# A change to a kernel

A Trainium2 kernel in Tile for eight cores. Each change is traced through the code before it is run; then its result is given, and at the end why.

## The inputs

From the reference program:

~~~python
D_MODEL = 1024
BATCH = 1
SEQ = 2048
DEPTH = 1
CHUNK = 64
SB_BLOCK = 128
EPS = 1e-6
DN_HEADS = 4
DN_DK = 128
DN_DV = 128
DN_CONV = 4
SB_HEADS = 8
SB_DH = 64
DN_WIDTH = DN_HEADS * DN_DV
SB_WIDTH = SB_HEADS * SB_DH
N_BRANCH = 2
A_QKV1 = 2 * DN_HEADS * DN_DK + DN_WIDTH
A_Z1 = A_QKV1 + DN_WIDTH
A_B1 = A_Z1 + DN_HEADS
A_A1 = A_B1 + DN_HEADS
B_QKV1 = A_A1 + 3 * SB_WIDTH
B_Z1 = B_QKV1 + SB_WIDTH
G1 = B_Z1 + N_BRANCH * D_MODEL
PROJ_WIDTH = G1
kernel_name = 'hybrid_deltanet_stickbreaking_gated_merge'
_drawn_inputs = setup_float32
def setup_float32(seed: int = 0) -> dict:
    key = jax.random.key(0)
    ks = jax.random.split(key, 14)
    f32 = jnp.float32
    nl = DEPTH
    nrm = jax.random.normal
    x = nrm(ks[0], (BATCH, SEQ, D_MODEL), f32)
    norm_gain = 1.0 + 0.02 * nrm(ks[1], (nl, D_MODEL), f32)
    w_in = nrm(ks[2], (nl, D_MODEL, PROJ_WIDTH), f32) * D_MODEL ** -0.5
    b_gate = 0.02 * nrm(ks[3], (nl, N_BRANCH * D_MODEL), f32)
    conv_w = nrm(ks[4], (nl, DN_CONV, A_QKV1), f32) * DN_CONV ** -0.5
    a_log = jnp.log(jax.random.uniform(ks[5], (nl, DN_HEADS), f32, minval=1.0, maxval=16.0))
    dt = jnp.exp(jax.random.uniform(ks[6], (nl, DN_HEADS), f32,
                                    minval=math.log(1e-3), maxval=math.log(1e-1)))
    dt_bias = dt + jnp.log(-jnp.expm1(-dt))
    dn_out_gain = 1.0 + 0.02 * nrm(ks[7], (nl, DN_DV), f32)
    sb_q_gain = 1.0 + 0.02 * nrm(ks[8], (nl, SB_DH), f32)
    sb_k_gain = 1.0 + 0.02 * nrm(ks[9], (nl, SB_DH), f32)
    w_up_a = nrm(ks[10], (nl, DN_WIDTH, D_MODEL), f32) * DN_WIDTH ** -0.5
    w_up_b = nrm(ks[11], (nl, SB_WIDTH, D_MODEL), f32) * SB_WIDTH ** -0.5
    w_out = nrm(ks[12], (nl, D_MODEL, D_MODEL), f32) * D_MODEL ** -0.5
    return {'x': x, 'norm_gain': norm_gain, 'w_in': w_in, 'b_gate': b_gate, 'conv_w': conv_w,
            'a_log': a_log, 'dt_bias': dt_bias, 'dn_out_gain': dn_out_gain,
            'sb_q_gain': sb_q_gain, 'sb_k_gain': sb_k_gain, 'w_up_a': w_up_a,
            'w_up_b': w_up_b, 'w_out': w_out}
def setup_float32(seed=0):
    import zlib
    import numpy as np
    out = dict(_drawn_inputs(seed))
    spreads = {}
    factors = {'norm_gain': 4.413,
     'b_gate': 8.0,
     'a_log': 2.764,
     'dn_out_gain': 8.0,
     'sb_q_gain': 8.0,
     'sb_k_gain': 8.0}
    for name, (base, spread) in spreads.items():
        noise = np.random.default_rng([zlib.crc32(name.encode()), seed]).standard_normal(out[name].shape)
        drawn = base * np.exp(spread * noise) if base else spread * noise
        out[name] = __import__('jax').numpy.asarray(drawn.astype(out[name].dtype))
    for name, factor in factors.items():
        out[name] = (out[name] * factor).astype(out[name].dtype)
    return out
def setup_inputs():
    return {k: jnp.asarray(v).astype(jnp.bfloat16) for k, v in setup_float32(0).items()}
~~~

## The kernel

This version passes the check below. Parts that the changes do not touch are left out, as marked.

~~~python
import numpy as np
import ml_dtypes
import concourse.bass as bass
from concourse import mybir
BF = mybir.dt.bfloat16
F32 = mybir.dt.float32
A = mybir.ActivationFunctionType
OP = mybir.AluOpType
AX = mybir.AxisListType
GROUPS = [list(range(8))]
S, D = 2048, 1024
NT = 8
CB = 2056
CG = 4104
def input_shard_spec():
    return {"x": (None, ("core_a", "core_b", "hbm"), None)}
def _constants():
    i = np.arange(128)
    r, c = i[:, None], i[None, :]
    cols = {}
    cols["ident"] = (r == c)
    cols["suf"] = (r >= c)
# ... lines 23 to 41 left out
def kernel(tc, ins, outs):
    nc = tc.nc
    PSUM = bass.MemoryType.PSUM
    x, w_in = ins["x"], ins["w_in"]
    out = outs[0]
    pid = nc.partition_id()
    hd = pid // 2
# ... lines 49 to 54 left out
    with contextlib.ExitStack() as es:
        P = es.enter_context(tc.tile_pool(name="big", bufs=1))
        W = es.enter_context(tc.tile_pool(name="work", bufs=2))
        PG = es.enter_context(tc.tile_pool(name="pg", bufs=3, space=PSUM))
        PB = es.enter_context(tc.tile_pool(name="pb", bufs=2, space=PSUM))
        PA = es.enter_context(tc.tile_pool(name="pa", bufs=2, space=PSUM))
        PT = es.enter_context(tc.tile_pool(name="pt", bufs=1, space=PSUM))
        early = contextlib.ExitStack()
        E = early.enter_context(tc.tile_pool(name="early", bufs=1))
        late = []
        EARLY = {"u", "wgT", "wgR", "wsT", "wsR", "dg", "prm", "tbb", "sqn", "actqk", "kbt", "dec", "qn"}
        LATE = {"rb", "oas", "wfin"}
        def t1(shape, dt, name):
            pool = E if name in EARLY else late[0] if name in LATE else P
            return pool.tile(shape, dt, name=name)
        def g3():
            return PG.tile([128, 4, 128], F32, name="g3", tag="pg")
        xs = t1([128, 2, D], BF, "xs")
# ... lines 73 to 76 left out
        C = {k: cbt[:, o:o + n] for k, (o, n) in off.items()}
        ident = C["ident"]
        W2 = w_in[0]
        def wcols(start, n):
            return W2[:, bass.ds(start, n)].rearrange("(k p) c -> p k c", p=128)
        ng8 = t1([8, 128], BF, "ng8")
# ... lines 83 to 85 left out
        sf = t1([128, 1], F32, "sf")
# ... lines 87 to 106 left out
        man = contextlib.ExitStack()
        man.enter_context(tc.manual_schedule(engines={mybir.EngineType.Activation}))
# ... lines 109 to 112 left out
        mh = t1([128, 4], F32, "mh")
        nc.vector.memset(mh[:], -0.5)
        xT = [t1([128, 8, 128], BF, "xT%d" % t) for t in range(2)]
        xn = E.tile([128, 2, D], BF, name="xn", tag="e4")
# ... lines 117 to 119 left out
        ppn = PA.tile([128, 8], BF, name="ppn", tag="pa")
# ... lines 121 to 123 left out
        for t in range(2):
# ... lines 125 to 128 left out
            pt = PG.tile([128, 8, 128], BF, name="ptr", tag="pg")
# ... lines 130 to 132 left out
        xa = [P.tile([128, 8, 8, 128], BF, name="xa%d" % t, tag="xa%d" % t) for t in range(2)]
        with tc.collective(replica_groups=GROUPS, shared_outs=[xa[0][:], xa[1][:]], sems=2) as cc:
            incs = [cc.remote_dma_broadcast_einops(xa[t][:], xT[t][:], remote_sem=cc.sems[t], repeat="R p k f -> S p R k f") for t in range(2)]
            for t in range(2):
                cc.wait_inc(cc.sems[t], incs[t], acquire=[xa[t][:]])
        ppf = PA.tile([128, 128], BF, name="ppf", tag="pa")
        nc.tensor.transpose(ppf[:], prm[:], ident)
        nc.vector.tensor_copy(pf[:, 8:37], ppf[:, 8:37])
        def held(dst, src):
            one = dst
            while len(one.shape) > 2:
                one = one[:, 0]
            nc.gpsimd.tensor_copy(one[0:1, 0:1], xa[0][0:1, 0, 0, 0:1])
            nc.sync.dma_start(dst, src)
# ... lines 147 to 155 left out
        wgc = [P.tile([128, 8, 512], BF, name="wg%d" % c, tag="wg%d" % c) for c in range(4)]
# ... lines 157 to 164 left out
        for p in range(2):
            for b in range(3):
# ... lines 167 to 170 left out
                if p:
                    ph = PA.tile([128, 4], F32, name="ph", tag="pa")
# ... lines 173 to 178 left out
        cva = E.tile([128, 1024], F32, name="cva", tag="e4")
# ... lines 180 to 195 left out
        def norm(b, n):
            dst, on = ((qn, "o128"), (kn, "ones"))[b]
            sl = slice(512 * n, 512 * n + 512)
            pn = g3()
            nc.tensor.matmul(pn[:].rearrange("p a f -> p (a f)"), C[on], sqn[:, b, sl], start=True, stop=True)
            rr = W.tile([128, 512], F32, name="rr")
            nc.scalar.activation(rr[:], pn[:].rearrange("p a f -> p (a f)"), A.Ln, bias=epx[:, b:b + 1])
            nc.scalar.activation(rr[:], rr[:], A.Exp, scale=-0.5)
            nc.vector.tensor_tensor(dst[:, sl], actqk[:, b, sl], rr[:], OP.mult)
        norm(1, 0)
        norm(1, 1)
        zg = t1([128, NT, 128], BF, "zg")
        ba = t1([128, NT, 2], F32, "ba")
        for t0, n in ((0, 3), (3, 3), (6, 2)):
            pz = PB.tile([128, 3, 136], F32, name="pz", tag="pb")
            for j in range(n):
                t = t0 + j
                for k in range(8):
                    nc.tensor.matmul(pz[:, j, :], xa[t % 2][:, bass.ds(s4 + t // 2, 1), k, :].rearrange("p o f -> p (o f)"), wgR[:, k, :], start=(k == 0), stop=(k == 7))
            nc.vector.tensor_copy(ba[:, t0:t0 + n, 0:1], pz[:, 0:n, bass.ds(128 + hd, 1)])
            nc.vector.tensor_copy(ba[:, t0:t0 + n, 1:2], pz[:, 0:n, bass.ds(132 + hd, 1)])
            nc.vector.tensor_copy(zg[:, t0:t0 + n, :], pz[:, 0:n, 0:128])
        albf = t1([128, 2], F32, "albf")
        nc.vector.tensor_copy(albf[:], alb[:])
        negA = t1([128, 1], F32, "negA")
# ... lines 221 to 223 left out
        gx = t1([128, 2, NT], F32, "gx")
        beta = t1([128, NT], F32, "beta")
        nc.vector.tensor_scalar(gx[:, 0, :], ba[:, :, 1], albf[:, 1:2], None, OP.add)
        nc.vector.tensor_scalar_mul(gx[:, 1, :], gx[:, 0, :], -1.0)
        nc.vector.tensor_tensor(gx[:, 1, :], gx[:, 0, :], gx[:, 1, :], OP.min)
        nc.scalar.activation(gx[:, 1, :], gx[:, 1, :], A.Exp)
        nc.scalar.activation(gx[:, 1, :], gx[:, 1, :], A.Ln, bias=1.0)
        nc.vector.scalar_tensor_tensor(gg[:], gx[:, 0, :], 0.0, gx[:, 1, :], OP.max, OP.add)
        nc.vector.tensor_scalar_mul(gg[:], gg[:], negA[:, 0:1])
# ... lines 233 to 235 left out
        pgc = PA.tile([128, 3, NT], F32, name="pgc", tag="pa")
# ... lines 237 to 243 left out
        bge = t1([128, NT], F32, "bge")
        nc.vector.tensor_tensor(bge[:], beta[:], egs[:, 0, :], OP.mult)
        tgf = E.tile([128, NT, 128], F32, name="tgf", tag="e4")
        tbb = t1([128, NT, 128], BF, "tbb")
        b8 = [128, NT, 128]
        nc.vector.tensor_tensor(tgf[:], triF.unsqueeze(1).to_broadcast(b8), gg[:].unsqueeze(2).to_broadcast(b8), OP.mult)
        nc.vector.tensor_tensor(tbb[:], ident.unsqueeze(1).to_broadcast(b8), beta[:].unsqueeze(2).to_broadcast(b8), OP.mult)
        egl = []
        dec = t1([128, NT, 128], BF, "dec")
        qd = t1([128, 1024], BF, "qd")
        kbt = t1([128, 1024], BF, "kbt")
        for n in range(2):
            sl = slice(512 * n, 512 * n + 512)
            pg = g3()
            nc.tensor.matmul(pg[:], onesF, tgf[:, 4 * n:4 * n + 4, :], start=True, stop=True)
            pb = g3()
            nc.tensor.matmul(pb[:], C["ones"], tbb[:, 4 * n:4 * n + 4, :], start=True, stop=True)
            nc.vector.tensor_tensor(kbt[:, sl], kn[:, sl], pb[:].rearrange("p a b -> p (a b)"), OP.mult)
            dm = W.tile([128, 4, 128], F32, name="dm", bufs=1)
            for j in range(4):
                t = 4 * n + j
                nc.vector.scalar_tensor_tensor(dm[:, j, :], pg[:, j, :], ngc[:, t:t + 1], C["neg"], OP.add, OP.add)
            nc.scalar.activation(dec[:, 4 * n:4 * n + 4, :], dm[:], A.Exp)
            eg = W.tile([128, 512], BF, name="eg")
            nc.scalar.activation(eg[:], pg[:].rearrange("p a b -> p (a b)"), A.Exp)
            egl.append(eg)
        MT = t1([128, NT, 128], BF, "MT")
        QK = t1([128, NT, 128], BF, "QK")
        Xc = P.tile([128, NT, 128], BF, name="Xc", tag="Xc")
        Yc = t1([128, NT, 128], BF, "Yc")
        def bc(m):
            return m.unsqueeze(1).to_broadcast([128, 4, 128])
        for n in range(2):
            tl = slice(4 * n, 4 * n + 4)
            pk = g3()
            for j in range(4):
                sl = slice(128 * (4 * n + j), 128 * (4 * n + j) + 128)
                nc.tensor.matmul(pk[:, j, :], kn[:, sl], kbt[:, sl], start=True, stop=True)
            nc.vector.tensor_tensor(MT[:, tl, :], pk[:], dec[:, tl, :], OP.mult)
            c0 = W.tile([128, 4, 128], BF, name="cl%d" % n, bufs=3)
            nc.vector.tensor_tensor(c0[:], MT[:, tl, :], bc(C["m0"]), OP.mult)
            nc.vector.tensor_tensor(Yc[:, tl, :], bc(ident), c0[:], OP.subtract)
            px = PA.tile([128, 4, 128], BF, name="px", tag="pa")
            for j in range(4):
                nc.tensor.transpose(px[:, j, :], Yc[:, 4 * n + j, :], ident)
            nc.scalar.copy(Xc[:, tl, :], px[:])
        def qpart(n):
            tl = slice(4 * n, 4 * n + 4)
            norm(0, n)
            pq = g3()
            for j in range(4):
                sl = slice(128 * (4 * n + j), 128 * (4 * n + j) + 128)
                nc.tensor.matmul(pq[:, j, :], kn[:, sl], qn[:, sl], start=True, stop=True)
            nc.vector.tensor_tensor(QK[:, tl, :], pq[:], dec[:, tl, :], OP.mult)
            sl = slice(512 * n, 512 * n + 512)
            nc.gpsimd.tensor_tensor(qd[:, sl], qn[:, sl], egl[n][:], OP.mult)
        vz = t1([128, 16, 128], BF, "vz")
        def vproj(t0):
            pv = PB.tile([128, 4, 128], F32, name="pv", tag="pb")
            for j in range(4):
                t = t0 + j
                for k in range(8):
                    nc.tensor.matmul(pv[:, j, :], xa[t % 2][:, t // 2, k, :], wsR[:, k, :], start=(k == 0), stop=(k == 7))
            nc.vector.tensor_copy(vz[:, t0:t0 + 4, :], pv[:])
        qk = P.tile([128, S], BF, name="qk", tag="qk")
        kT = P.tile([64, S], BF, name="kT", tag="kT")
# ... lines 310 to 315 left out
        def qkproj(h, p):
            pq = PB.tile([128, 4, 128], F32, name="pq", tag="pb")
            for k in range(8):
                nc.tensor.matmul(pq[:], wsT[:, k, :], xa[p][:, 4 * h:4 * h + 4, k, :], start=(k == 0), stop=(k == 7))
            qr = qrs[h, p] = W.tile([128, 4, 128], F32, name="qr", bufs=4)
            nc.vector.tensor_copy(qr[:], pq[:])
        def qknorm(h, p):
            qr = qrs[h, p]
            sq = W.tile([128, 4, 128], BF, name="sqb")
            nc.scalar.activation(sq[:], qr[:], A.Square)
            pn = PA.tile([128, 4, 128], F32, name="pn", tag="pa")
            nc.tensor.matmul(pn[:], C["bd"], sq[:], start=True, stop=True)
            rr = W.tile([128, 4, 128], F32, name="rr")
            nc.scalar.activation(rr[:], pn[:], A.Ln, bias=epx[:, 1:2])
            nc.scalar.activation(rr[:], rr[:], A.Exp, scale=-0.5)
            dst = qkv[:, 4 * h:4 * h + 4, p, :]
            nc.vector.scalar_tensor_tensor(dst, qr[:], qks[:, 0:1], rr[:], OP.mult, OP.mult)
            nc.sync.dma_start(ktv[:, 4 * h:4 * h + 4, p, :], dst[64:128])
        vp = t1([128, 16, 64], BF, "vp")
        def shifted(ps, h, stop):
            v8 = vz[:, 8 * h:8 * h + 8, 0:64]
            nc.tensor.matmul(ps[:], C["sh"], v8, start=True, stop=False)
            lo = 1 if h == 0 else 0
            nc.tensor.matmul(ps[:, lo:8, :], C["sh0"], vz[:, 8 * h + lo - 1:8 * h + 7, 0:64], start=False, stop=stop)
        def diffs(h):
            pd = PB.tile([128, 8, 64], F32, name="pd", tag="pb")
            shifted(pd, h, True)
            nc.vector.tensor_tensor(vp[:, 8 * h:8 * h + 8, :], pd[:], vz[:, 8 * h:8 * h + 8, 0:64], OP.subtract)
        b4 = [128, 4, 128]
        def level(n, l):
            tl = slice(4 * n, 4 * n + 4)
            cl = W.tile(b4, BF, name="cl%d" % n, bufs=3)
            (nc.vector if l < 3 else nc.gpsimd).tensor_tensor(cl[:], MT[:, tl, :], bc(C["m%d" % l]), OP.mult)
            pT = g3()
            for j in range(4):
                nc.tensor.matmul(pT[:, j, :], cl[:, j, :], Xc[:, 4 * n + j, :], start=True, stop=True)
            IT = W.tile(b4, BF, name="IT%d" % n)
            nc.vector.tensor_tensor(IT[:], bc(ident), pT[:], OP.subtract)
            if l < 6:
                pX = g3()
                for j in range(4):
                    nc.tensor.matmul(pX[:, j, :], Yc[:, 4 * n + j, :], IT[:, j, :], start=True, stop=True)
            pY = g3()
            for j in range(4):
                nc.tensor.matmul(pY[:, j, :], IT[:, j, :], Yc[:, 4 * n + j, :], start=True, stop=True)
            if l < 6:
                nc.scalar.copy(Xc[:, tl, :], pX[:])
            nc.scalar.copy(Yc[:, tl, :], pY[:])
        def rows(n):
            tl = slice(4 * n, 4 * n + 4)
            pt = PA.tile([128, 4, 256], BF, name="ptk", tag="pa")
            for j in range(4):
                t = 4 * n + j
                sl = slice(128 * t, 128 * t + 128)
                nc.tensor.transpose(pt[:, j, 0:128], kn[:, sl], ident)
                nc.tensor.transpose(pt[:, j, 128:256], actv[:, sl], ident)
            nc.vector.tensor_tensor(kg[:, tl, 0:128], pt[:, :, 0:128], bge[:, tl].unsqueeze(2).to_broadcast(b4), OP.mult)
            nc.vector.tensor_tensor(kg[:, tl, 128:256], pt[:, :, 128:256], beta[:, tl].unsqueeze(2).to_broadcast(b4), OP.mult)
            nc.vector.tensor_tensor(kd[:, tl, :], pt[:, :, 0:128], egs[:, 2, tl].unsqueeze(2).to_broadcast(b4), OP.mult)
        def solve(n):
            tl = slice(4 * n, 4 * n + 4)
            for t in (4 * n, 4 * n + 2):
                pw = PG.tile([128, 2, 256], F32, name="pw", tag="pg")
                for j in range(2):
                    nc.tensor.matmul(pw[:, j, :], Yc[:, t + j, :], kg[:, t + j, :], start=True, stop=True)
                nc.scalar.copy(wu[:, t:t + 2, :], pw[:])
            p1 = g3()
            for j in range(4):
                nc.tensor.matmul(p1[:, j, :], wu[:, 4 * n + j, 0:128], kd[:, 4 * n + j, :], start=True, stop=True)
            for j in range(4):
                t = 4 * n + j
                nc.vector.scalar_tensor_tensor(AT[:, t, :], ident, egs[:, 1, t:t + 1], p1[:, j, :], OP.mult, OP.subtract)
            p2 = g3()
            for j in range(4):
                nc.tensor.matmul(p2[:, j, :], kd[:, 4 * n + j, :], wu[:, 4 * n + j, 128:256], start=True, stop=True)
            nc.scalar.copy(Bm[:, tl, :], p2[:])
        def wtr(n):
            tl = slice(4 * n, 4 * n + 4)
            p3 = g3()
            for j in range(4):
                nc.tensor.matmul(p3[:, j, :], kg[:, 4 * n + j, 0:128], Yc[:, 4 * n + j, :], start=True, stop=True)
            nc.scalar.copy(wT[:, tl, :], p3[:])
        def chain(St, first, ts):
            for t in ts:
                if first and t == 0:
                    nc.vector.tensor_copy(St[:, 1, :], Bm[:, 0, :])
                    continue
                if not first and t == NT - 1:
                    break
                pS = PA.tile([128, 128], F32, name="pS", tag="pa")
                nc.tensor.matmul(pS[:], AT[:, t, :], St[:, t, :], start=True, stop=True)
                nc.vector.tensor_tensor(St[:, t + 1, :], pS[:], Bm[:, t, :], OP.add)
        oacc = t1([128, 16, 64], F32, "oacc")
        def sb_z(k0):
            pz = PB.tile([128, 2, 256], F32, name="psz", tag="pb")
            for j in range(2):
                kb = k0 + j
                w = 256 if kb < 15 else 128
                nc.tensor.matmul(pz[:, j, 0:w], kT[:, 128 * kb:128 * kb + 128], qk[0:64, 128 * kb:128 * kb + w], start=True, stop=True)
            if k0 < 14:
                nc.scalar.activation(sp[:, k0:k0 + 2, :], pz[:], A.Softplus)
            else:
                nc.scalar.activation(sp[:, 14, :], pz[:, 0, :], A.Softplus)
                nc.scalar.activation(sp[:, 15, 0:128], pz[:, 1, 0:128], A.Softplus)
            k2 = C["kltq"].unsqueeze(1).to_broadcast([128, 2, 128])
            nc.gpsimd.tensor_tensor(sp[:, k0:k0 + 2, 0:128], sp[:, k0:k0 + 2, 0:128], k2, OP.mult)
        def sb_f(k0):
            pe = PB.tile([128, 2, 256], F32, name="pe", tag="pb")
            if k0 < 14:
                nc.tensor.matmul(pe[:], C["suf"], sp[:, k0:k0 + 2, :], start=True, stop=False)
                nc.tensor.matmul(pe[:, :, 128:256], C["ones"], sp[:, k0 + 1:k0 + 3, 0:128], start=False, stop=True)
                nc.scalar.activation(Fm[:, k0:k0 + 2, :], pe[:], A.Exp, scale=-1.0)
            else:
                nc.tensor.matmul(pe[:, 0, :], C["suf"], sp[:, 14, :], start=True, stop=False)
                nc.tensor.matmul(pe[:, 0, 128:256], C["ones"], sp[:, 15, 0:128], start=False, stop=True)
                nc.tensor.matmul(pe[:, 1, 0:128], C["suf"], sp[:, 15, 0:128], start=True, stop=True)
                nc.scalar.activation(Fm[:, 14, :], pe[:, 0, :], A.Exp, scale=-1.0)
                nc.scalar.activation(Fm[:, 15, 0:128], pe[:, 1, 0:128], A.Exp, scale=-1.0)
            k2 = C["kltq"].unsqueeze(1).to_broadcast([128, 2, 128])
            nc.vector.tensor_tensor(Fm[:, k0:k0 + 2, 0:128], Fm[:, k0:k0 + 2, 0:128], k2, OP.mult)
        def sb_av(h):
            po = PB.tile([128, 8, 64], F32, name="po", tag="pb")
            shifted(po, h, False)
            for j in range(8):
                b = 8 * h + j
                if b:
                    nc.tensor.matmul(po[:, j, :], Fm[:, b - 1, 128:256], vp[:, b - 1, :], start=False, stop=False)
                nc.tensor.matmul(po[:, j, :], Fm[:, b, 0:128], vp[:, b, :], start=False, stop=(j == 7))
            nc.vector.tensor_copy(oacc[:, 8 * h:8 * h + 8, :], po[:])
        gt = t1([128, 16, 256], BF, "gt")
        hbg = t1([128, 17], F32, "hbg")
        pgt = PT.tile([128, 2, 256], F32, name="pgt")
        def gate(m):
            pg = pgt[:, m % 2, :]
            for t in range(2):
                for k in range(8):
                    nc.tensor.matmul(pg[:, 128 * t:128 * t + 128], wgc[m // 4][:, k, 128 * (m % 4):128 * (m % 4) + 128], xT[t][:, k, :], start=(k == 0), stop=(k == 7))
            nc.scalar.activation(gt[:, m, :], pg, A.Tanh, bias=hbg[:, m:m + 1], scale=0.5)
        qkproj(0, 0)
        qkproj(0, 1)
        level(0, 1)
        level(1, 1)
        qkproj(1, 0)
        qkproj(1, 1)
        qknorm(0, 0)
        qknorm(0, 1)
        level(0, 2)
        level(1, 2)
        qknorm(1, 0)
        qknorm(1, 1)
        level(0, 3)
        level(1, 3)
        for t0 in range(0, 16, 4):
            vproj(t0)
        qpart(0)
        qpart(1)
        diffs(0)
        diffs(1)
        early.close()
        late.append(es.enter_context(tc.tile_pool(name="late", bufs=1, reuse_waits="tile")))
        wfin = t1([128, 16, D], BF, "wfin")
        wua, wub, wo = wfin[:, 0:4, :], wfin[:, 4:8, :], wfin[:, 8:16, :]
        for w, nm in ((wub, "w_up_b"), (wua, "w_up_a"), (wo, "w_out")):
            nc.sync.dma_start(w, ins[nm][0].rearrange("(k p) c -> p k c", p=128))
        x1 = P.tile([128, 8, 1024], BF, name="x1", tag="xa1")
        kg = x1[:, 0:2, :].rearrange("p a (t f) -> p (a t) f", f=256)
        wu = x1[:, 2:4, :].rearrange("p a (t f) -> p (a t) f", f=256)
        kd, wT, AT, Bm = (x1[:, i, :].rearrange("p (t f) -> p t f", f=128) for i in range(4, 8))
        spF = P.tile([128, 2, 16, 256], BF, name="spF", tag="xa0")
        sp, Fm = spF[:, 0], spF[:, 1]
        rows(0)
        rows(1)
        sb_z(0)
        sb_z(2)
        level(0, 4)
        level(1, 4)
        sb_z(4)
        sb_z(6)
        sb_z(8)
        level(0, 5)
        level(1, 5)
        sb_z(10)
        sb_z(12)
        sb_z(14)
        man.close()
        nc.vector.tensor_copy(hbg[0:1, :], sp[0:1, 15, 0:17])
        nc.vector.tensor_scalar_mul(hbg[:, 0:16], bgf, 0.5)
        nc.vector.memset(hbg[:, 16:17], 0.0)
        level(0, 6)
        level(1, 6)
        for k0 in range(0, 16, 2):
            sb_f(k0)
        S1 = t1([128, NT + 1, 128], BF, "S1")
        solve(0)
        chain(S1, True, range(0, 4))
        solve(1)
        chain(S1, True, range(4, 8))
        wtr(0)
        wtr(1)
        Sg = t1([128, 8, 128], BF, "Sg")
        with tc.collective(replica_groups=GROUPS, shared_outs=[Sg[:]], sems=1) as cc:
            (recv,) = cc.sems
            inc = cc.remote_dma_broadcast_einops(Sg[:], S1[:, NT, :], remote_sem=recv, repeat="R p f -> S p R f")
            cc.wait_inc(recv, inc, acquire=[Sg[:]])
        sb_av(0)
        sb_av(1)
        zh = P.tile([128, 2, 16, 64], BF, name="zh", tag="Yz")
        zt, zu = zh[:, 0], zh[:, 1]
        nc.scalar.activation(zu, vz[:, :, 64:128], A.Tanh, scale=0.5, bias=hbg[:, 16:17])
        nc.vector.scalar_tensor_tensor(zt, zu, 1.0, vz[:, :, 64:128], OP.add, OP.mult)
        th = zh[:, 1].rearrange("p (t a) f -> p t (a f)", a=2)
        nc.scalar.activation(th, zg[:], A.Tanh, scale=0.5, bias=hbg[:, 16:17])
        nc.vector.scalar_tensor_tensor(zg[:], th, 1.0, zg[:], OP.add, OP.mult)
        nc.gpsimd.tensor_tensor(zg[:], zg[:], dng[:].unsqueeze(1).to_broadcast([128, NT, 128]), OP.mult)
        fm = t1([1, 1], F32, "fm")
        fi = t1([1, 1], mybir.dt.int32, "fi")
        nc.vector.tensor_reduce(fm[:], Fm[0:1, 1:15, 128:256], AX.XY, OP.max)
        nc.vector.tensor_scalar(fi[:], fm[:], 0.0, None, OP.is_gt)
        for m in range(8, 16):
            gate(m)
        ET = mybir.EngineType
        flag = nc.values_load(fi[0:1, 0:1], engines=[ET.PE, ET.Activation, ET.DVE], min_val=0, max_val=1)
        sFx = P.tile([128, 2, 16, 128], BF, name="sFx", tag="wg2")
        spx, Fx = sFx[:, 0], sFx[:, 1]
        with tc.If(flag > 0):
            for b in range(2, 16):
                for k0 in range(0, b - 1, 4):
                    n = min(4, b - 1 - k0)
                    pz = PB.tile([128, 4, 128], F32, name="pfz", tag="pb")
                    for j in range(n):
                        nc.tensor.matmul(pz[:, j, :], kT[:, 128 * (k0 + j):128 * (k0 + j) + 128], qk[0:64, 128 * b:128 * b + 128], start=True, stop=True)
                    nc.scalar.activation(spx[:, k0:k0 + n, :], pz[:, 0:n, :], A.Softplus)
                for k0 in range(0, b - 1, 4):
                    n = min(4, b - 1 - k0)
                    pe = PB.tile([128, 4, 128], F32, name="pfe", tag="pb")
                    nc.tensor.matmul(pe[:, 0:n, :], C["suf"], spx[:, k0:k0 + n, :], start=True, stop=True)
                    nc.scalar.activation(Fx[:, k0:k0 + n, :], pe[:, 0:n, :], A.Exp, scale=-1.0)
                pcar = PA.tile([128, 16], F32, name="pcar", tag="pa")
                for kb in range(b + 1):
                    st = spx[:, kb, :] if kb < b - 1 else sp[:, b - 1, 128:256] if kb == b - 1 else sp[:, b, 0:128]
                    nc.tensor.matmul(pcar[:], st, C["step"][:, 16 - kb:32 - kb], start=(kb == 0), stop=(kb == b))
                ce = W.tile([128, 16], F32, name="ce")
                nc.scalar.activation(ce[:], pcar[:], A.Exp, scale=-1.0)
                for k0 in range(0, b - 1, 8):
                    n = min(8, b - 1 - k0)
                    po = PB.tile([128, 8, 64], F32, name="pfo", tag="pb")
                    for j in range(n):
                        nc.tensor.matmul(po[:, j, :], Fx[:, k0 + j, :], vp[:, k0 + j, :], start=True, stop=True)
                    ow = W.tile([128, 8, 64], F32, name="ow", bufs=1)
                    nc.vector.tensor_tensor(ow[:, 0:n, :], po[:, 0:n, :], ce[:, k0:k0 + n].unsqueeze(2).to_broadcast([128, n, 64]), OP.mult)
                    orow = W.tile([128, 64], F32, name="orow", bufs=1)
                    nc.vector.tensor_reduce(orow[:], ow[:, 0:n, :].rearrange("p k d -> p d k"), AX.X, OP.add)
                    nc.vector.tensor_tensor(oacc[:, b, :], oacc[:, b, :], orow[:], OP.add)
        ob = P.tile([128, 16, 64], BF, name="ob", tag="kT")[:]
        nc.vector.scalar_tensor_tensor(ob, oacc[:], 0.5, zt, OP.mult, OP.mult)
        rb = t1([128, 8, 2, 64], BF, "rb")
        with tc.collective(replica_groups=GROUPS, shared_outs=[rb[:]], sems=1) as cc:
            i1 = cc.remote_dma_broadcast_einops(rb[:], ob, remote_sem=cc.sems[0], rearrange="R p (S t) f -> S p R t f", sizes={"S": 8, "t": 2})
            cc.wait_inc(cc.sems[0], i1, acquire=[rb[:]])
        S2 = P.tile([128, NT, 128], BF, name="S2", tag="Xc")
        nc.vector.tensor_scalar_mul(S2[:, 0, :], Sg[:, bass.ds(2 * hd, 1), :].rearrange("p o f -> p (o f)"), sf[:, 0:1])
        oas = t1([128, 16, 128], BF, "oas")
        ss = t1([128, NT], F32, "sso")
        ro = t1([128, NT], F32, "ro")
        def outp(n):
            tl = slice(4 * n, 4 * n + 4)
            pv = g3()
            for j in range(4):
                nc.tensor.matmul(pv[:, j, :], wT[:, 4 * n + j, :], S2[:, 4 * n + j, :], start=True, stop=True)
            vn = W.tile([128, 4, 128], BF, name="vn")
            nc.vector.tensor_tensor(vn[:], wu[:, tl, 128:256], pv[:], OP.subtract)
            po = g3()
            for j in range(4):
                t = 4 * n + j
                nc.tensor.matmul(po[:, j, :], qd[:, 128 * t:128 * t + 128], S2[:, t, :], start=True, stop=False)
                nc.tensor.matmul(po[:, j, :], QK[:, t, :], vn[:, j, :], start=False, stop=True)
            for j in range(4):
                jk = W.tile([128, 128], BF, name="jk")
                nc.scalar.activation(jk[:], po[:, j, :], A.Square, accum_out=ss[:, 4 * n + j:4 * n + j + 1])
            nc.vector.tensor_scalar(ss[:, tl], ss[:, tl], 4.0 / 128, 4e-6, OP.mult, OP.add)
            nc.gpsimd.tensor_tensor(ro[:, tl], ss[:, tl], mh[:], OP.pow)
            for j in range(4):
                t = 4 * n + j
                nc.vector.scalar_tensor_tensor(oas[:, t, :], po[:, j, :], ro[:, t:t + 1], zg[:, t, :], OP.mult, OP.mult)
            nc.scalar.copy(oas[:, 8 + 4 * n:12 + 4 * n, :], oas[:, tl, :])
        chain(S2, False, range(0, 3))
        outp(0)
        chain(S2, False, range(3, 8))
        outp(1)
        for m in range(8):
            gate(m)
        ra = P.tile([128, 8, 2, 128], BF, name="ra", tag="qk")
        with tc.collective(replica_groups=GROUPS, shared_outs=[ra[:]], sems=1) as cc:
            i0 = cc.remote_dma_broadcast_einops(ra[:], oas[:], remote_sem=cc.sems[0], rearrange="R p (S t) f -> S p R t f", sizes={"S": 8, "t": 2})
            cc.wait_inc(cc.sems[0], i0, acquire=[ra[:]])
        ro4 = P.tile([128, 4, 2, 4, 128], BF, name="ro4", tag="wg2")
        rbS = ro4[:, 0].rearrange("p t c (h f) -> p t (c h) f", h=2)
        nc.vector.tensor_copy(rbS, rb[:].rearrange("p h t f -> p t h f"))
        obT = ro4[:, 1]
        mbuf = P.tile([128, 2, 8, 128], F32, name="mbuf", tag="wg3")
        gtv = gt[:].rearrange("p m (t f) -> p t m f", t=2)
        for t in range(2):
            pt2 = PA.tile([128, 4, 128], BF, name="pto2", tag="pa")
            for c in range(4):
                nc.tensor.transpose(pt2[:, c, :], rbS[:, t, 2 * c:2 * c + 2, :].rearrange("p h f -> p (h f)"), ident)
            nc.vector.tensor_copy(obT[:, t], pt2[:])
            for m0 in (0, 4):
                pb = PB.tile([128, 4, 128], F32, name="pyb", tag="pb")
                for j in range(4):
                    m = m0 + j
                    for c in range(4):
                        nc.tensor.matmul(pb[:, j, :], wub[:, c, 128 * m:128 * m + 128], obT[:, t, c, :], start=(c == 0), stop=(c == 3))
                nc.vector.scalar_tensor_tensor(mbuf[:, t, m0:m0 + 4, :], gtv[:, t, 8 + m0:12 + m0, :], 1.0, pb[:], OP.add, OP.mult)
        rs = (pid // 4)
        raS = ro4[:, 2]
        ra5 = ra[:].rearrange("p (h s) t f -> p h s t f", s=2)
        oaT = ro4[:, 3]
        mg = P.tile([128, 2, 8, 128], BF, name="mg", tag="wg0")
        yo = [P.tile([128, D], BF, name="yo%d" % t, tag="yo%d" % t) for t in range(2)]
        ya = [P.tile([128, 8, D], BF, name="ya%d" % t, tag="xa%d" % t) for t in range(2)]
        for t in range(2):
            nc.vector.tensor_copy(raS[:, t], ra5[:, :, bass.ds(rs, 1), t, :].rearrange("p h o f -> p h (o f)"))
            pt = PA.tile([128, 4, 128], BF, name="pto", tag="pa")
            for c in range(4):
                nc.tensor.transpose(pt[:, c, :], raS[:, t, c, :], ident)
            nc.vector.tensor_copy(oaT[:, t], pt[:])
            for m0 in (0, 4):
                pa = PB.tile([128, 4, 128], F32, name="pya", tag="pb")
                for j in range(4):
                    m = m0 + j
                    for c in range(4):
                        nc.tensor.matmul(pa[:, j, :], wua[:, c, 128 * m:128 * m + 128], oaT[:, t, c, :], start=(c == 0), stop=(c == 3))
                ma = W.tile([128, 4, 128], F32, name="qr", bufs=4)
                nc.vector.scalar_tensor_tensor(ma[:], gtv[:, t, m0:m0 + 4, :], 1.0, pa[:], OP.add, OP.mult)
                nc.vector.tensor_tensor(mg[:, t, m0:m0 + 4, :], ma[:], mbuf[:, t, m0:m0 + 4, :], OP.add)
            for e in range(2):
                py = PG.tile([128, 512], F32, name="py", tag="pg")
                for m in range(8):
                    nc.tensor.matmul(py[:], mg[:, t, m, :], wo[:, m, 512 * e:512 * e + 512], start=(m == 0), stop=(m == 7))
                nc.vector.scalar_tensor_tensor(yo[t][:, 512 * e:512 * e + 512], py[:], 0.5, xs[:, t, 512 * e:512 * e + 512], OP.mult, OP.add)
        with tc.collective(replica_groups=GROUPS, shared_outs=[ya[0][:], ya[1][:]], sems=2) as cc:
            incs = [cc.remote_dma_broadcast_einops(ya[t][:], yo[t][:], remote_sem=cc.sems[t], repeat="R p d -> S p R d") for t in range(2)]
            for t in range(2):
                cc.wait_inc(cc.sems[t], incs[t], acquire=[ya[t][:]])
        ov = out[0].rearrange("(r t p) d -> t p r d", r=8, p=128)
        for t in range(2):
            nc.sync.dma_start(ov[t], ya[t][:])
~~~

## The check

Each version is built for the chip and then run in the instruction-level simulator with its race detector on. The run must end, and the outputs must be finite and agree with the reference within bounds. A version can fail by a data race, a semaphore race, a deadlock, NaN or inf, wrong values, a read of memory that it has not written, or a refusal by the build. The simulator fills memory that was never written with NaN and refuses most reads of bytes that still belong to an earlier tile. Tile gives a tile its slot at its first write; tiles of one tag take their slots in the order in which the code first writes them, while other ready work may be reordered; a deadlock over slots is found when the kernel is built. The race detector takes semaphore waits and drains, with what follows from them, as order. Queue order serves between TensorE's matmuls and transposes, except in the row-tile case below; on another engine it does not order a compute instruction's write after an earlier compute instruction's read, whatever the distance. It also counts as data races, when nothing orders them, two engines on one PSUM bank and 32-partition quadrant, reads included; two matmuls from different row tiles of one tiling mode into one bank and quadrant; and two Pool instructions in which different Q7 cores both read or both write the same 16 partitions, the cores being counted from each operand's start partition. A wait on an engine's compute instruction covers its earlier compute instructions. Most reads of SBUF or PSUM bytes last written under another tensor's name are refused, padding included.

## Change 1, to the kernel above

~~~diff
--- before.py
+++ after.py
@@ -2,6 +2,12 @@
 import ml_dtypes
 import concourse.bass as bass
 from concourse import mybir
+from concourse.libnrt import (
+    TRN2_NUM_CORES_PER_NODE as NODE,
+    PhysicalAddress,
+    get_dma_mask_from_physical,
+    logical_to_physical_core_id,
+)
 BF = mybir.dt.bfloat16
 F32 = mybir.dt.float32
 A = mybir.ActivationFunctionType
@@ -203,7 +209,6 @@
             nc.scalar.activation(rr[:], rr[:], A.Exp, scale=-0.5)
             nc.vector.tensor_tensor(dst[:, sl], actqk[:, b, sl], rr[:], OP.mult)
         norm(1, 0)
-        norm(1, 1)
         zg = t1([128, NT, 128], BF, "zg")
         ba = t1([128, NT, 2], F32, "ba")
         for t0, n in ((0, 3), (3, 3), (6, 2)):
@@ -214,7 +219,8 @@
                     nc.tensor.matmul(pz[:, j, :], xa[t % 2][:, bass.ds(s4 + t // 2, 1), k, :].rearrange("p o f -> p (o f)"), wgR[:, k, :], start=(k == 0), stop=(k == 7))
             nc.vector.tensor_copy(ba[:, t0:t0 + n, 0:1], pz[:, 0:n, bass.ds(128 + hd, 1)])
             nc.vector.tensor_copy(ba[:, t0:t0 + n, 1:2], pz[:, 0:n, bass.ds(132 + hd, 1)])
-            nc.vector.tensor_copy(zg[:, t0:t0 + n, :], pz[:, 0:n, 0:128])
+            nc.scalar.copy(zg[:, t0:t0 + n, :], pz[:, 0:n, 0:128])
+            norm(*((1, 1), (0, 0), (0, 1))[t0 // 3])
         albf = t1([128, 2], F32, "albf")
         nc.vector.tensor_copy(albf[:], alb[:])
         negA = t1([128, 1], F32, "negA")
@@ -247,12 +253,12 @@
         tbb = t1([128, NT, 128], BF, "tbb")
         b8 = [128, NT, 128]
         nc.vector.tensor_tensor(tgf[:], triF.unsqueeze(1).to_broadcast(b8), gg[:].unsqueeze(2).to_broadcast(b8), OP.mult)
-        nc.vector.tensor_tensor(tbb[:], ident.unsqueeze(1).to_broadcast(b8), beta[:].unsqueeze(2).to_broadcast(b8), OP.mult)
+        nc.gpsimd.tensor_tensor(tbb[:], ident.unsqueeze(1).to_broadcast(b8), beta[:].unsqueeze(2).to_broadcast(b8), OP.mult)
         egl = []
         dec = t1([128, NT, 128], BF, "dec")
         qd = t1([128, 1024], BF, "qd")
         kbt = t1([128, 1024], BF, "kbt")
-        for n in range(2):
+        def decay(n):
             sl = slice(512 * n, 512 * n + 512)
             pg = g3()
             nc.tensor.matmul(pg[:], onesF, tgf[:, 4 * n:4 * n + 4, :], start=True, stop=True)
@@ -273,7 +279,7 @@
         Yc = t1([128, NT, 128], BF, "Yc")
         def bc(m):
             return m.unsqueeze(1).to_broadcast([128, 4, 128])
-        for n in range(2):
+        def mstart(n):
             tl = slice(4 * n, 4 * n + 4)
             pk = g3()
             for j in range(4):
@@ -289,7 +295,6 @@
             nc.scalar.copy(Xc[:, tl, :], px[:])
         def qpart(n):
             tl = slice(4 * n, 4 * n + 4)
-            norm(0, n)
             pq = g3()
             for j in range(4):
                 sl = slice(128 * (4 * n + j), 128 * (4 * n + j) + 128)
@@ -445,30 +450,39 @@
         gt = t1([128, 16, 256], BF, "gt")
         hbg = t1([128, 17], F32, "hbg")
         pgt = PT.tile([128, 2, 256], F32, name="pgt")
+        def ghalf(m, t):
+            pg = pgt[:, m % 2, :]
+            for k in range(8):
+                nc.tensor.matmul(pg[:, 128 * t:128 * t + 128], wgc[m // 4][:, k, 128 * (m % 4):128 * (m % 4) + 128], xT[t][:, k, :], start=(k == 0), stop=(k == 7))
+            if t:
+                nc.scalar.activation(gt[:, m, :], pg, A.Tanh, bias=hbg[:, m:m + 1], scale=0.5)
         def gate(m):
-            pg = pgt[:, m % 2, :]
-            for t in range(2):
-                for k in range(8):
-                    nc.tensor.matmul(pg[:, 128 * t:128 * t + 128], wgc[m // 4][:, k, 128 * (m % 4):128 * (m % 4) + 128], xT[t][:, k, :], start=(k == 0), stop=(k == 7))
-            nc.scalar.activation(gt[:, m, :], pg, A.Tanh, bias=hbg[:, m:m + 1], scale=0.5)
+            ghalf(m, 0)
+            ghalf(m, 1)
         qkproj(0, 0)
+        qknorm(0, 0)
+        decay(0)
         qkproj(0, 1)
+        qknorm(0, 1)
+        decay(1)
+        qkproj(1, 0)
+        qknorm(1, 0)
+        mstart(0)
+        mstart(1)
         level(0, 1)
+        qkproj(1, 1)
+        qknorm(1, 1)
         level(1, 1)
-        qkproj(1, 0)
-        qkproj(1, 1)
-        qknorm(0, 0)
-        qknorm(0, 1)
+        vproj(0)
+        vproj(4)
         level(0, 2)
         level(1, 2)
-        qknorm(1, 0)
-        qknorm(1, 1)
+        qpart(0)
+        qpart(1)
+        vproj(8)
+        vproj(12)
         level(0, 3)
         level(1, 3)
-        for t0 in range(0, 16, 4):
-            vproj(t0)
-        qpart(0)
-        qpart(1)
         diffs(0)
         diffs(1)
         early.close()
@@ -483,33 +497,29 @@
         kd, wT, AT, Bm = (x1[:, i, :].rearrange("p (t f) -> p t f", f=128) for i in range(4, 8))
         spF = P.tile([128, 2, 16, 256], BF, name="spF", tag="xa0")
         sp, Fm = spF[:, 0], spF[:, 1]
-        rows(0)
-        rows(1)
-        sb_z(0)
-        sb_z(2)
+        for k0 in range(0, 8, 2):
+            sb_z(k0)
         level(0, 4)
-        level(1, 4)
-        sb_z(4)
-        sb_z(6)
-        sb_z(8)
-        level(0, 5)
-        level(1, 5)
-        sb_z(10)
-        sb_z(12)
-        sb_z(14)
+        for k0 in range(8, 16, 2):
+            sb_z(k0)
         man.close()
         nc.vector.tensor_copy(hbg[0:1, :], sp[0:1, 15, 0:17])
         nc.vector.tensor_scalar_mul(hbg[:, 0:16], bgf, 0.5)
         nc.vector.memset(hbg[:, 16:17], 0.0)
+        level(1, 4)
+        rows(0)
+        level(0, 5)
+        level(1, 5)
+        rows(1)
         level(0, 6)
         level(1, 6)
-        for k0 in range(0, 16, 2):
-            sb_f(k0)
         S1 = t1([128, NT + 1, 128], BF, "S1")
         solve(0)
         chain(S1, True, range(0, 4))
         solve(1)
         chain(S1, True, range(4, 8))
+        for k0 in range(0, 16, 2):
+            sb_f(k0)
         wtr(0)
         wtr(1)
         Sg = t1([128, 8, 128], BF, "Sg")
@@ -531,7 +541,7 @@
         fi = t1([1, 1], mybir.dt.int32, "fi")
         nc.vector.tensor_reduce(fm[:], Fm[0:1, 1:15, 128:256], AX.XY, OP.max)
         nc.vector.tensor_scalar(fi[:], fm[:], 0.0, None, OP.is_gt)
-        for m in range(8, 16):
+        for m in range(8, 8 + 5):
             gate(m)
         ET = mybir.EngineType
         flag = nc.values_load(fi[0:1, 0:1], engines=[ET.PE, ET.Activation, ET.DVE], min_val=0, max_val=1)
@@ -566,52 +576,83 @@
                     orow = W.tile([128, 64], F32, name="orow", bufs=1)
                     nc.vector.tensor_reduce(orow[:], ow[:, 0:n, :].rearrange("p k d -> p d k"), AX.X, OP.add)
                     nc.vector.tensor_tensor(oacc[:, b, :], oacc[:, b, :], orow[:], OP.add)
+        man = contextlib.ExitStack()
+        man.enter_context(tc.manual_schedule(engines={ET.PE, ET.DVE, ET.Activation}))
+        fill = [(m, t) for m in list(range(8 + 5, 16)) + list(range(8)) for t in range(2)]
+        def filler(n=1):
+            for _ in range(n):
+                if fill:
+                    ghalf(*fill.pop(0))
+        S2 = P.tile([128, NT, 128], BF, name="S2", tag="Xc")
+        oas = t1([128, 16, 128], BF, "oas")
+        ss = t1([128, NT], F32, "sso")
+        ro = t1([128, NT], F32, "ro")
         ob = P.tile([128, 16, 64], BF, name="ob", tag="kT")[:]
+        rb = t1([128, 8, 2, 64], BF, "rb")
+        ra = P.tile([128, 8, 2, 128], BF, name="ra", tag="qk")
+        vns, pos = {}, {}
+        def opv(n):
+            tl = slice(4 * n, 4 * n + 4)
+            pv = g3()
+            for j in range(4):
+                nc.tensor.matmul(pv[:, j, :], wT[:, 4 * n + j, :], S2[:, 4 * n + j, :], start=True, stop=True)
+            vn = vns[n] = W.tile([128, 4, 128], BF, name="vn")
+            nc.vector.tensor_tensor(vn[:], wu[:, tl, 128:256], pv[:], OP.subtract)
+        def opo(n):
+            po = pos[n] = g3()
+            for j in range(4):
+                t = 4 * n + j
+                nc.tensor.matmul(po[:, j, :], qd[:, 128 * t:128 * t + 128], S2[:, t, :], start=True, stop=False)
+                nc.tensor.matmul(po[:, j, :], QK[:, t, :], vns[n][:, j, :], start=False, stop=True)
+            for j in range(4):
+                jk = W.tile([128, 128], BF, name="jk")
+                nc.scalar.activation(jk[:], po[:, j, :], A.Square, accum_out=ss[:, 4 * n + j:4 * n + j + 1])
+        def oend(n):
+            po = pos[n]
+            tl = slice(4 * n, 4 * n + 4)
+            nc.vector.tensor_scalar(ss[:, tl], ss[:, tl], 4.0 / 128, 4e-6, OP.mult, OP.add)
+            nc.gpsimd.tensor_tensor(ro[:, tl], ss[:, tl], mh[:], OP.pow)
+            for j in range(4):
+                t = 4 * n + j
+                nc.vector.scalar_tensor_tensor(oas[:, t, :], po[:, j, :], ro[:, t:t + 1], zg[:, t, :], OP.mult, OP.mult)
+            nc.scalar.copy(oas[:, 8 + 4 * n:12 + 4 * n, :], oas[:, tl, :])
+        def step(t):
+            chain(S2, False, [t])
+        nc.vector.tensor_scalar_mul(S2[:, 0, :], Sg[:, bass.ds(2 * hd, 1), :].rearrange("p o f -> p (o f)"), sf[:, 0:1])
+        step(0)
+        filler()
+        step(1)
         nc.vector.scalar_tensor_tensor(ob, oacc[:], 0.5, zt, OP.mult, OP.mult)
-        rb = t1([128, 8, 2, 64], BF, "rb")
         with tc.collective(replica_groups=GROUPS, shared_outs=[rb[:]], sems=1) as cc:
             i1 = cc.remote_dma_broadcast_einops(rb[:], ob, remote_sem=cc.sems[0], rearrange="R p (S t) f -> S p R t f", sizes={"S": 8, "t": 2})
             cc.wait_inc(cc.sems[0], i1, acquire=[rb[:]])
-        S2 = P.tile([128, NT, 128], BF, name="S2", tag="Xc")
-        nc.vector.tensor_scalar_mul(S2[:, 0, :], Sg[:, bass.ds(2 * hd, 1), :].rearrange("p o f -> p (o f)"), sf[:, 0:1])
-        oas = t1([128, 16, 128], BF, "oas")
-        ss = t1([128, NT], F32, "sso")
-        ro = t1([128, NT], F32, "ro")
-        def outp(n):
-            tl = slice(4 * n, 4 * n + 4)
-            pv = g3()
-            for j in range(4):
-                nc.tensor.matmul(pv[:, j, :], wT[:, 4 * n + j, :], S2[:, 4 * n + j, :], start=True, stop=True)
-            vn = W.tile([128, 4, 128], BF, name="vn")
-            nc.vector.tensor_tensor(vn[:], wu[:, tl, 128:256], pv[:], OP.subtract)
-            po = g3()
-            for j in range(4):
-                t = 4 * n + j
-                nc.tensor.matmul(po[:, j, :], qd[:, 128 * t:128 * t + 128], S2[:, t, :], start=True, stop=False)
-                nc.tensor.matmul(po[:, j, :], QK[:, t, :], vn[:, j, :], start=False, stop=True)
-            for j in range(4):
-                jk = W.tile([128, 128], BF, name="jk")
-                nc.scalar.activation(jk[:], po[:, j, :], A.Square, accum_out=ss[:, 4 * n + j:4 * n + j + 1])
-            nc.vector.tensor_scalar(ss[:, tl], ss[:, tl], 4.0 / 128, 4e-6, OP.mult, OP.add)
-            nc.gpsimd.tensor_tensor(ro[:, tl], ss[:, tl], mh[:], OP.pow)
-            for j in range(4):
-                t = 4 * n + j
-                nc.vector.scalar_tensor_tensor(oas[:, t, :], po[:, j, :], ro[:, t:t + 1], zg[:, t, :], OP.mult, OP.mult)
-            nc.scalar.copy(oas[:, 8 + 4 * n:12 + 4 * n, :], oas[:, tl, :])
-        chain(S2, False, range(0, 3))
-        outp(0)
-        chain(S2, False, range(3, 8))
-        outp(1)
-        for m in range(8):
-            gate(m)
-        ra = P.tile([128, 8, 2, 128], BF, name="ra", tag="qk")
+        filler()
+        step(2)
+        filler()
+        opv(0)
+        step(3)
+        filler()
+        step(4)
+        filler()
+        opo(0)
+        step(5)
+        filler()
+        step(6)
+        filler()
+        opv(1)
+        oend(0)
+        filler(2)
+        opo(1)
+        filler(4)
+        oend(1)
         with tc.collective(replica_groups=GROUPS, shared_outs=[ra[:]], sems=1) as cc:
             i0 = cc.remote_dma_broadcast_einops(ra[:], oas[:], remote_sem=cc.sems[0], rearrange="R p (S t) f -> S p R t f", sizes={"S": 8, "t": 2})
             cc.wait_inc(cc.sems[0], i0, acquire=[ra[:]])
+        filler(len(fill))
         ro4 = P.tile([128, 4, 2, 4, 128], BF, name="ro4", tag="wg2")
         rbS = ro4[:, 0].rearrange("p t c (h f) -> p t (c h) f", h=2)
         nc.vector.tensor_copy(rbS, rb[:].rearrange("p h t f -> p t h f"))
-        obT = ro4[:, 1]
+        obT, raS, oaT = ro4[:, 1], ro4[:, 2], ro4[:, 3]
         mbuf = P.tile([128, 2, 8, 128], F32, name="mbuf", tag="wg3")
         gtv = gt[:].rearrange("p m (t f) -> p t m f", t=2)
         for t in range(2):
@@ -619,6 +660,7 @@
             for c in range(4):
                 nc.tensor.transpose(pt2[:, c, :], rbS[:, t, 2 * c:2 * c + 2, :].rearrange("p h f -> p (h f)"), ident)
             nc.vector.tensor_copy(obT[:, t], pt2[:])
+        for t in range(2):
             for m0 in (0, 4):
                 pb = PB.tile([128, 4, 128], F32, name="pyb", tag="pb")
                 for j in range(4):
@@ -627,36 +669,63 @@
                         nc.tensor.matmul(pb[:, j, :], wub[:, c, 128 * m:128 * m + 128], obT[:, t, c, :], start=(c == 0), stop=(c == 3))
                 nc.vector.scalar_tensor_tensor(mbuf[:, t, m0:m0 + 4, :], gtv[:, t, 8 + m0:12 + m0, :], 1.0, pb[:], OP.add, OP.mult)
         rs = (pid // 4)
-        raS = ro4[:, 2]
         ra5 = ra[:].rearrange("p (h s) t f -> p h s t f", s=2)
-        oaT = ro4[:, 3]
         mg = P.tile([128, 2, 8, 128], BF, name="mg", tag="wg0")
-        yo = [P.tile([128, D], BF, name="yo%d" % t, tag="yo%d" % t) for t in range(2)]
+        yo = [P.tile([128, 512], BF, name="yo%d" % i, tag="yo%d" % i) for i in range(4)]
         ya = [P.tile([128, 8, D], BF, name="ya%d" % t, tag="xa%d" % t) for t in range(2)]
-        for t in range(2):
+        def rot(t):
             nc.vector.tensor_copy(raS[:, t], ra5[:, :, bass.ds(rs, 1), t, :].rearrange("p h o f -> p h (o f)"))
             pt = PA.tile([128, 4, 128], BF, name="pto", tag="pa")
             for c in range(4):
                 nc.tensor.transpose(pt[:, c, :], raS[:, t, c, :], ident)
             nc.vector.tensor_copy(oaT[:, t], pt[:])
-            for m0 in (0, 4):
-                pa = PB.tile([128, 4, 128], F32, name="pya", tag="pb")
-                for j in range(4):
-                    m = m0 + j
-                    for c in range(4):
-                        nc.tensor.matmul(pa[:, j, :], wua[:, c, 128 * m:128 * m + 128], oaT[:, t, c, :], start=(c == 0), stop=(c == 3))
-                ma = W.tile([128, 4, 128], F32, name="qr", bufs=4)
-                nc.vector.scalar_tensor_tensor(ma[:], gtv[:, t, m0:m0 + 4, :], 1.0, pa[:], OP.add, OP.mult)
-                nc.vector.tensor_tensor(mg[:, t, m0:m0 + 4, :], ma[:], mbuf[:, t, m0:m0 + 4, :], OP.add)
-            for e in range(2):
-                py = PG.tile([128, 512], F32, name="py", tag="pg")
-                for m in range(8):
-                    nc.tensor.matmul(py[:], mg[:, t, m, :], wo[:, m, 512 * e:512 * e + 512], start=(m == 0), stop=(m == 7))
-                nc.vector.scalar_tensor_tensor(yo[t][:, 512 * e:512 * e + 512], py[:], 0.5, xs[:, t, 512 * e:512 * e + 512], OP.mult, OP.add)
-        with tc.collective(replica_groups=GROUPS, shared_outs=[ya[0][:], ya[1][:]], sems=2) as cc:
-            incs = [cc.remote_dma_broadcast_einops(ya[t][:], yo[t][:], remote_sem=cc.sems[t], repeat="R p d -> S p R d") for t in range(2)]
-            for t in range(2):
-                cc.wait_inc(cc.sems[t], incs[t], acquire=[ya[t][:]])
+        def upa(t, m0):
+            pa = PB.tile([128, 4, 128], F32, name="pya", tag="pb")
+            for j in range(4):
+                m = m0 + j
+                for c in range(4):
+                    nc.tensor.matmul(pa[:, j, :], wua[:, c, 128 * m:128 * m + 128], oaT[:, t, c, :], start=(c == 0), stop=(c == 3))
+            ma = W.tile([128, 4, 128], F32, name="qr", bufs=4)
+            nc.vector.scalar_tensor_tensor(ma[:], gtv[:, t, m0:m0 + 4, :], 1.0, pa[:], OP.add, OP.mult)
+            nc.vector.tensor_tensor(mg[:, t, m0:m0 + 4, :], ma[:], mbuf[:, t, m0:m0 + 4, :], OP.add)
+        def outproj(t, e):
+            py = PG.tile([128, 512], F32, name="py", tag="pg")
+            for m in range(8):
+                nc.tensor.matmul(py[:], mg[:, t, m, :], wo[:, m, 512 * e:512 * e + 512], start=(m == 0), stop=(m == 7))
+            nc.vector.scalar_tensor_tensor(yo[2 * t + e][:], py[:], 0.5, xs[:, t, 512 * e:512 * e + 512], OP.mult, OP.add)
+        rot(0)
+        rot(1)
+        upa(0, 0)
+        upa(0, 4)
+        upa(1, 0)
+        outproj(0, 0)
+        outproj(0, 1)
+        upa(1, 4)
+        outproj(1, 0)
+        outproj(1, 1)
+        man.close()
+        dst0 = {}
+        for nd in range(2):
+            for lg in range(NODE):
+                dst0[nd, lg] = logical_to_physical_core_id(lg - lg % 8, nd, trn_type="TRN2")
+        with tc.collective(replica_groups=GROUPS, shared_outs=[ya[0][:], ya[1][:]], sems=4) as cc:
+            for arm in tc.SwitchCoreId([ET.Pool], n=256):
+                rank = arm.logical % 8
+                nd = arm.node_id_4 & 1
+                pd = dst0[nd, arm.logical]
+                pa = PhysicalAddress.from_phys(pd)
+                for i in range(4):
+                    t, e = divmod(i, 2)
+                    cc.remote_dma(ya[t][:, rank, 512 * e:512 * e + 512], yo[i][:], remote_sem=cc.sems[i], pid=pa.pnc, routing_id=pa.rid, dma_engine_mask=get_dma_mask_from_physical(arm.pa.phys, pd))
+                if rank == 0:
+                    total = 0
+                    for lg in range(arm.logical, arm.logical + 8):
+                        total += bin(get_dma_mask_from_physical(logical_to_physical_core_id(lg, nd, trn_type="TRN2"), pd)).count("1")
+                    for i in range(4):
+                        t, e = divmod(i, 2)
+                        cc.wait_inc(cc.sems[i], total, acquire=[ya[t][:, :, 512 * e:512 * e + 512]])
         ov = out[0].rearrange("(r t p) d -> t p r d", r=8, p=128)
-        for t in range(2):
-            nc.sync.dma_start(ov[t], ya[t][:])
+        with tc.If(pid == 0):
+            for i in range(4):
+                t, e = divmod(i, 2)
+                nc.sync.dma_start(ov[t][:, :, 512 * e:512 * e + 512], ya[t][:, :, 512 * e:512 * e + 512])
~~~

### Trace

1. Hunks in order.
- Imports of `NODE`, `PhysicalAddress` and mask helpers.
- `norm(1, 1)`, `norm(0, 0)`, `norm(0, 1)` move into the z loop; `zg` is copied by ScalarE from `pz` (tag "pb").
- `tbb` is built on Pool.
- The decay and M-start loops become `decay(n)` and `mstart(n)`; `qpart` loses its `norm`.
- `gate` splits into `ghalf`, on the bank `pgt`.
- Call order around `qkproj`, `level`, `vproj`, `rows`, `sb_z`, `sb_f` changes.
- Gates 8..12 stay before the `If`; the other eleven become `filler`.
- A second `manual_schedule` covers PE, DVE and Activation.
- `outp` becomes `opv`, `opo`, `oend`, with `step`.
- `yo` becomes four [128, 512] tiles; the last broadcast becomes remote DMAs to rank 0 over 4 semaphores; only `pid == 0` stores `out`.

2. z loop. `t0` takes 0, 3, 6, so `t0 // 3` is 0, 1, 2 and selects (1,1), (0,0), (0,1); with the earlier `norm(1, 0)` all four halves are covered. `pz` is 3·136·4 = 1632 bytes, within a bank. DVE reads it twice and ScalarE once: could the two engines collide on the bank? The tiles are pool tiles and Tile serializes same-bank access by two engines. ScalarE may read PSUM and writes bf16 into SBUF, which is legal. Whether `sqn[:, 0]` is complete by then lies in lines 180 to 195, left out; the function is defined after those lines, and Tile follows the data in any case.

3. `tbb` on Pool. Operands are `ident`, `beta` and `tbb`, all SBUF, all from partition 0 over 128 partitions, so each Q7 core keeps its own 16. Readers are PE matmuls in `decay`, ordered by Tile. No PSUM operand reaches Pool.

4. `decay` and `mstart`. Are values ready in the new order? `decay(0)`, `decay(1)` write `kbt`, `dec` and append `egl[0]`, `egl[1]`; `mstart(0)`, `mstart(1)` follow, then `level(0, 1)`. `kn` is finished by `norm(1, 1)` in the z loop. `qpart` reads `egl[n]`, `qn`, `dec`, all earlier. `eg` has two slots for two tiles. In PG, `decay(0)` takes two of three slots and `decay(1)` takes the third plus the first freed; `pg` is freed by `nc.scalar.activation(eg[:]...`, before the next iteration in the Activation order. No cycle.

5. Early pool. `early.close()` still follows `qpart(1)`, `vproj(12)` and `diffs(1)`. Late uses of early names: `rows` reads `kn`, `actv`, `kg`, none in `EARLY`; `sb_z` reads `kT`, `qk`. `level(1, 3)` precedes the close and later levels read `MT`, `Xc`, `Yc`, which are not early. Closed by the `EARLY` set.

6. xa reuse. `x1` (tag "xa1") is now first written by `rows(0)`, after `sb_z` writes `spF` (tag "xa0"). Different tags, so neither waits for the other's first write. Last readers of both `xa` tiles are `vproj` and `qkproj`, earlier in the code. `held` reads `xa[0]` too and precedes.

7. `sb_z(0..6)`, `level(0, 4)`, `sb_z(8..14)`: eight calls write all of `sp` except `sp[:, 15, 128:256]`. `sb_f` at 14 reads `sp[:, 15, 0:128]` only; at 12 it reads `sp[:, 13:15, 0:128]`. The `fm` reduction takes `Fm[0:1, 1:15, 128:256]`, written through block 14. No unwritten read. `rows(0)`, `rows(1)` precede `solve(0)`; `wtr` follows `kg`. All `level(n, 6)` precede `solve`.

8. Gates. `ghalf(m, 0)` then `ghalf(m, 1)` write columns 0:128 and 128:256 of `pgt[:, m % 2]`. Can another group open between? The PSUM page of the Trainium skill says `first_mm` clears bits of the bank but not data; each half finishes its eight matmuls before another starts in that bank, so nothing open is cleared. The fill list is 13, 14, 15, 0..7 twice: 22 halves. Fillers issue 7, then 2, then 4 = 13, and `filler(len(fill))` issues 9. A pair split by a chain step still ends with its `t == 1` activation. All 16 columns of `gt` are written before `mbuf` and `mg` read them.

9. Weight tags. `sFx` takes "wg2" after gates 8..11, the only users of `wgc[2]`; gate 12 uses `wgc[3]`. `mbuf` on "wg3" is written after fillers 13..15, `mg` on "wg0" after 0..3. Closed by the order of `filler(len(fill))` before `ro4`.

10. Chain. `S2[:, 0]` comes from `Sg`. `step(0)`, `step(1)`, `step(2)` write columns 1, 2, 3; `opv(0)` reads 0..3. `step(3)`..`step(6)` write 4..7; `opv(1)` reads 4..7. `opo(n)` follows `opv(n)`. PG: `pv0`, `po0`, `pv1` fill three slots, `po1` reuses `pv0`, already read by the `vn` subtraction. `po0` lives until `oend(0)`, before `opo(1)`. In the fixed orders each producer precedes its consumer, so no cycle over PE, DVE and Activation.

11. Collectives in the fixed order. Could DVE block on `rb` before its own data leaves? `ob` is written before the `rb` exchange, `oend(1)` finishes `oas` before `rbS` reads `rb`. Neither send therefore needs DVE work that stands behind DVE's reads of `rb` or `ra`. `ob` takes "kT" and `ra` "qk", whose last readers are in the `If` above.

12. Tail. `rot(0)`, `rot(1)` write `oaT`. `upa(0,0)`, `upa(0,4)` complete `mg[:, 0]` before `outproj(0, e)`; `upa(1,0)`, `upa(1,4)` precede `outproj(1, e)`. `yo[2 * t + e]` gives 0..3, matching `divmod(i, 2)`. Space is 4·1024 bytes against 2·2048, unchanged.

13. Gather. Each rank sends [128, 512] to `ya[t][:, rank, 512e:512e+512]`: eight ranks and two `e` tile `ya` without overlap. `lg - lg % 8` is rank 0 of the group. Per semaphore the count is the sum of mask bits over the eight senders to `pd`, the same function and arguments as the send. Would it equal the increments? It does if each engine in the mask posts one, which agrees with the DMA page's account of one increment per participating engine; the left-open point is `remote_dma` itself. Each `i` has its own semaphore, so no other increment can satisfy it, and the full total means all landed.

14. Other ranks have no `cc.wait_inc` here and never read `ya`. The store is under `pid == 0`, behind the acquire. Is `out` on the other cores read? The printed check does not say per core; this is the largest open point, as is the destination being ready, which the collective's `shared_outs` covers.

15. Forecast: nothing traced races, starves a slot or reads unwritten bytes. The riskiest access is the store from `ya` on rank 0, closed by `cc.wait_inc(cc.sems[i], total, acquire=...)`. A wrong increment total would hang; an output expected from every core would show NaN. A pass is the likelier result.

Verdict before the run: it passes the check (chance of passing: 77 in 100).

### Result

The version passed the check.

## Why change 1 passed

A near version read memory that it had not written, or went out of bounds:

~~~text
concourse.bass_interp.WorkerFailure: Worker process crashed during simulation: 4 (exit code 1), 5 (exit code 1), 8 (exit code 1)
Worker 4 raised RuntimeError: Attempt to read data for sbuf tensor ya0_2464 (id: 200) accessed memory that's potentially conflicting with
- spF_958 (line 498, id: 103)
(The other workers' errors are in this exception's `raised`, and on stderr.)
~~~

From that version to this one:

~~~diff
--- before.py
+++ after.py
@@ -726,5 +726,6 @@
                         cc.wait_inc(cc.sems[i], total, acquire=[ya[t][:, :, 512 * e:512 * e + 512]])
         ov = out[0].rearrange("(r t p) d -> t p r d", r=8, p=128)
-        for i in range(4):
-            t, e = divmod(i, 2)
-            nc.sync.dma_start(ov[t][:, :, 512 * e:512 * e + 512], ya[t][:, :, 512 * e:512 * e + 512])
+        with tc.If(pid == 0):
+            for i in range(4):
+                t, e = divmod(i, 2)
+                nc.sync.dma_start(ov[t][:, :, 512 * e:512 * e + 512], ya[t][:, :, 512 * e:512 * e + 512])
~~~

The change is likeliest to break at the final store. Every core now pushes its four `yo` tiles to one place, `pid=pa.pnc` with `pd = dst0[nd, arm.logical]`, which is rank 0 of its group. On the other seven cores nothing fills `ya`.

`ya[0]` has tag "xa0", the slot that `spF` used. The line that keeps this right is `with tc.If(pid == 0):` around the four `nc.sync.dma_start(ov[t]...` stores.

The near version differs only in lacking that line, so every core read its own `ya`. Worker 4's message names the pair: a read of `ya0_2464` that meets `spF_958`, bytes of the earlier tile.

The wait could not stop this. `cc.wait_inc` declares a gain and makes later readers of the acquired buffer wait for it. It stands in the `rank == 0` arms, and the join pads the other arms up to their count, so a store after the join passes on every core.

On rank 0 the same declaration holds each store until all eight senders' data for that `(t, e)` has arrived. The deciding rule, no read of bytes still belonging to an earlier tile, comes from the message and the stated check. A clash of `ya[1]` with `x1` in "xa1" is likely, but the printed message does not show it.

On a chip. No chip run of this version is shown, and a pass in the simulator leaves that open.

The trace in hindsight. Step 14 decided it: "The store is under `pid == 0`". It did not name the stale `spF` bytes that the line prevents. Step 15 credits only the `wait_inc`, which covers rank 0's arrivals and not the other cores. Its "A wrong increment total would hang" is too wide: that holds for a total that is too large, while one that is too small would let the store go before all the data has landed.

Step 5 is false in "`rows` reads `kn`, `actv`, `kg`": `rows` writes `kg`. Step 7 is false in "reads `sp[:, 15, 0:128]` only": at 14 `sb_f` also reads `sp[:, 14, :]`.

The filler count of step 8 recounts correctly: 7 + 2 + 4 = 13 of 22, leaving 9. Step 13's total and step 14's question about `out` on other cores are settled for this check by the pass. Step 2 rested partly on left-out lines, and step 14's "which the collective's `shared_outs` covers" on a guess.

To carry over. When a broadcast to all cores becomes a push to one core and nothing else fills the destination tile on the others, check that every later read of that tile runs only on that core, since elsewhere its slot may still hold the earlier tile of its tag and a wait declared in one arm does not prevent the read.
